# A change to a kernel

A Trainium2 kernel in Tile for eight cores. Each change is traced through the code before it is run; then its result is given, and at the end why.

## The inputs

From the reference program:

~~~python
D_MODEL = 1024
BATCH = 1
SEQ = 256
DEPTH = 2
N_MEM = 256
N_MIXERS = 2
N_CONV_LAYERS = (DEPTH + 1) // 2
N_NSA_LAYERS = DEPTH // 2
CONV_WIDTH = 3
NSA_HEADS = 16
NSA_HEAD_DIM = D_MODEL // NSA_HEADS
NSA_KV_GROUPS = 4
NSA_HPG = NSA_HEADS // NSA_KV_GROUPS
CMP_BLOCK = 32
CMP_STRIDE = 16
CMP_HIDDEN = 2 * NSA_HEAD_DIM
SEL_BLOCK = 64
SEL_TOPK = 16
SEL_FORCE = 1.0e4
WINDOW = 512
Q_BLOCK = 128
XATTN_HEADS = 4
XATTN_HEAD_DIM = 128
XATTN_WIDTH = XATTN_HEADS * XATTN_HEAD_DIM
MIX_WIDTH = D_MODEL + XATTN_WIDTH
CONV_IN_WIDTH = 3 * D_MODEL + XATTN_WIDTH
NSA_IN_WIDTH = (NSA_HEADS * NSA_HEAD_DIM + 6 * NSA_KV_GROUPS * NSA_HEAD_DIM
                + 3 * NSA_HEADS + XATTN_WIDTH)
FFN_HIDDEN = ((8 * D_MODEL + 3 * 256 - 1) // (3 * 256)) * 256
REL_BUCKETS = 32
REL_MAX_DIST = 128
RMS_EPS = 1e-6
NEG = -1e30
kernel_name = "hybrid_shortconv_nsa_interleaved"
_drawn_inputs = setup_float32
def setup_float32(seed: int = 0) -> dict:
    key = jax.random.key(0)
    ks = jax.random.split(key, 24)
    nrm = lambda k, shape, fan_in: jax.random.normal(k, shape, jnp.float32) * (fan_in ** -0.5)
    gain = lambda k, shape: 1.0 + 0.1 * jax.random.normal(k, shape, jnp.float32)
    return {
        "x": jax.random.normal(ks[0], (BATCH, SEQ, D_MODEL), jnp.float32),
        "mem": jax.random.normal(ks[1], (BATCH, N_MEM, D_MODEL), jnp.float32),
        "norm_mix_g": gain(ks[2], (DEPTH, D_MODEL)),
        "norm_mem_g": gain(ks[3], (DEPTH, D_MODEL)),
        "norm_ffn_g": gain(ks[4], (DEPTH, D_MODEL)),
        "norm_final_g": gain(ks[5], (D_MODEL,)),
        "w_in_conv": nrm(ks[6], (N_CONV_LAYERS, D_MODEL, CONV_IN_WIDTH), D_MODEL),
        "conv_w": nrm(ks[7], (N_CONV_LAYERS, CONV_WIDTH, D_MODEL), CONV_WIDTH),
        "w_in_nsa": nrm(ks[8], (N_NSA_LAYERS, D_MODEL, NSA_IN_WIDTH), D_MODEL),
        "cmp_pos_k": 0.1 * jax.random.normal(ks[9], (N_NSA_LAYERS, CMP_BLOCK, NSA_HEAD_DIM), jnp.float32),
        "cmp_w1_k": nrm(ks[10], (N_NSA_LAYERS, CMP_BLOCK * NSA_HEAD_DIM, CMP_HIDDEN), CMP_BLOCK * NSA_HEAD_DIM),
        "cmp_w2_k": nrm(ks[11], (N_NSA_LAYERS, CMP_HIDDEN, NSA_HEAD_DIM), CMP_HIDDEN),
        "cmp_pos_v": 0.1 * jax.random.normal(ks[12], (N_NSA_LAYERS, CMP_BLOCK, NSA_HEAD_DIM), jnp.float32),
        "cmp_w1_v": nrm(ks[13], (N_NSA_LAYERS, CMP_BLOCK * NSA_HEAD_DIM, CMP_HIDDEN), CMP_BLOCK * NSA_HEAD_DIM),
        "cmp_w2_v": nrm(ks[14], (N_NSA_LAYERS, CMP_HIDDEN, NSA_HEAD_DIM), CMP_HIDDEN),
        "rel_bias": 0.5 * jax.random.normal(ks[15], (REL_BUCKETS, NSA_HEADS), jnp.float32),
        "w_mem_kv": nrm(ks[16], (DEPTH, D_MODEL, 2 * XATTN_WIDTH), D_MODEL),
        "w_out": nrm(ks[17], (DEPTH, MIX_WIDTH, D_MODEL), MIX_WIDTH),
        "w_ffn_in": nrm(ks[18], (DEPTH, D_MODEL, 2 * FFN_HIDDEN), D_MODEL),
        "w_ffn_out": nrm(ks[19], (DEPTH, FFN_HIDDEN, D_MODEL), FFN_HIDDEN),
    }
def setup_float32(seed=0):
    import zlib
    import numpy as np
    out = dict(_drawn_inputs(seed))
    spreads = {}
    factors = {'norm_mem_g': 5.544,
     'cmp_pos_k': 64.0,
     'cmp_pos_v': 3.762,
     'cmp_w1_k': 4.014,
     'cmp_w2_k': 3.787,
     'rel_bias': 2.959}
    for name, (base, spread) in spreads.items():
        noise = np.random.default_rng([zlib.crc32(name.encode()), seed]).standard_normal(out[name].shape)
        drawn = base * np.exp(spread * noise) if base else spread * noise
        out[name] = __import__('jax').numpy.asarray(drawn.astype(out[name].dtype))
    for name, factor in factors.items():
        out[name] = (out[name] * factor).astype(out[name].dtype)
    return out
def setup_inputs():
    return {k: jnp.asarray(v).astype(jnp.bfloat16) for k, v in setup_float32(0).items()}
~~~

## The kernel

This version passes the check below.

~~~python
import math
import numpy as np
from concourse import mybir, bass
A = mybir.AluOpType
AF = mybir.ActivationFunctionType
bf = mybir.dt.bfloat16
f32 = mybir.dt.float32
NEG = -1e30
EPS = 1e-6
def input_shard_spec():
    return {}
def _onehots():
    n = np.arange(512)
    nf = np.maximum(n, 1).astype(np.float32)
    large = 16 + (np.log(nf / np.float32(16)) / np.float32(math.log(8)) * np.float32(16)).astype(np.int32)
    bucket = np.where(n < 16, n, np.minimum(large, 31))
    fwd = np.zeros((33, 512), np.float32)
    rev = np.zeros((33, 512), np.float32)
    for i in range(512):
        d = i - 256
        fwd[bucket[d] if d >= 0 else 32, i] = 1.0
        d = 255 - i
        rev[bucket[d] if d >= 0 else 32, i] = 1.0
    return np.concatenate([fwd, rev], axis=1)
class _InOrder:
    def __init__(self, tc, eng):
        self._tc, self._eng = tc, eng
    def __getattr__(self, name):
        f = getattr(self._eng, name)
        if not callable(f):
            return f
        def call(*a, **k):
            r = f(*a, **k)
            if hasattr(r, "ins"):
                self._tc.keep_in_program_order(r)
            return r
        return call
def kernel(tc, ins, outs):
    nc = tc.nc
    out = outs[0]
    G = [list(range(8))]
    import ml_dtypes
    oh_dram = nc.inline_tensor(_onehots().astype(ml_dtypes.bfloat16))
    ud = nc.dram_tensor("u_rep", [2, 128, 512], bf)
    with tc.sbuf_pool(name="sb", bufs=1) as P, tc.sbuf_pool(name="wk", bufs=2) as W2, \
            tc.psum_pool(name="ps", bufs=6) as PS, tc.psum_pool(name="pt", bufs=2) as PT:
        sb = lambda shape, dt, name: P.tile(shape, dt, name=name)
        wk = lambda shape, dt, name: W2.tile(shape, dt, name=name)
        bank = lambda: PS.tile([128, 512], f32, name="p")
        tbank = lambda: PT.tile([128, 8, 128], bf, name="t")
        T, V, S, PL, SP = (_InOrder(tc, e) for e in (nc.tensor, nc.vector, nc.scalar, nc.gpsimd, nc.sync))
        mm = T.matmul
        ex = []
        for l in range(4):
            for hf in range(2):
                rcv = sb([128, 8, 128], bf, f"rcv{l}{hf}")
                hT = sb([128, 8, 128], bf, f"hT{l}{hf}")
                ssr = sb([128, 8, 1], f32, f"ssr{l}{hf}")
                snd = sb([128, 8, 128], bf, f"snd{l}{hf}")
                hb = sb([128, 128], bf, f"hb{l}{hf}")
                ssb = sb([128, 1], f32, f"ssb{l}{hf}")
                ex.append((rcv, hT, ssr, snd, hb, ssb))
        with tc.collective(replica_groups=G, shared_outs=[t[:] for e in ex for t in e[:3]],
                           shared_ins=[t[:] for e in ex for t in e[3:]], sems=24) as cc:
            kp = lambda ap: ap.rearrange("(k p) c -> p k c", p=128)
            def load(name, ap, shape):
                t = sb(shape, bf, name)
                SP.dma_start(out=t[:], in_=ap)
                return t
            x_sb = sb([128, 2, 1024], bf, "x_sb")
            mem_sb = sb([128, 2, 1024], bf, "mem_sb")
            for t, nm in ((mem_sb, "mem"), (x_sb, "x")):
                for hf in range(2):
                    SP.dma_start(out=t[:, hf, :], in_=ins[nm][0, hf * 128:(hf + 1) * 128, :])
            ident = sb([128, 128], bf, "ident")
            PL.memset(ident[:], 1.0)
            PL.affine_select(out=ident[:], in_=ident[:], compare_op=A.is_equal, fill=0.0, base=0,
                             pattern=[[-1, 128]], channel_multiplier=1)
            identf = sb([128, 128], f32, "identf")
            PL.tensor_copy(identf[:], ident[:])
            pid = SP.partition_id()
            pidp = PL.partition_id()
            grows0 = sb([24, 128], bf, "grows0")
            grows = sb([32, 128], bf, "grows")
            grows2 = sb([32, 128], bf, "grows2")
            V.memset(grows[:], 0.0)
            oh = sb([33, 1024], bf, "oh")
            tab = sb([33, 2], bf, "tab")
            V.memset(tab[:], NEG)
            one_ = sb([128, 1], f32, "one_")
            V.memset(one_[:], 1.0)
            S.activation(one_[:], one_[:], AF.Exp)
            grp = pid // 2
            mhalf = sb([128, 4], f32, "mhalf")
            PL.memset(mhalf[:], -0.5)
            PL.memset(mhalf[:, 3:4], -1.0)
            fsc = sb([128, 2], f32, "fsc")
            PL.memset(fsc[:, 0:1], 4.0)
            PL.memset(fsc[:, 1:2], 2.0)
            nsc = sb([128, 3], f32, "nsc")
            PL.memset(nsc[:, 0:1], 1.0)
            PL.memset(nsc[:, 1:2], 4.0)
            PL.memset(nsc[:, 2:3], 128.0)
            ones = sb([128, 1], bf, "ones")
            PL.memset(ones[:], 1.0)
            vp = sb([128, 258], f32, "vp")
            PL.memset(vp[:, 0:2], 0.0)
            S.dma_start(out=grows0[0:8, :], in_=ins["norm_mix_g"][0].rearrange("(k p) -> k p", p=128))
            S.dma_start(out=grows0[8:24, :], in_=ins["norm_mem_g"].rearrange("l (k p) -> (l k) p", p=128))
            def load_wkv(l):
                t = sb([128, 8, 192], bf, f"wkv{l}")
                wm = kp(ins["w_mem_kv"][l])
                SP.dma_start(out=t[:, :, 0:128], in_=wm[:, :, bass.ds(grp * 128, 128)])
                SP.dma_start(out=t[:, :, 128:192], in_=wm[:, :, bass.ds(pid * 64 + 512, 64)])
                return t
            def load_wo(l):
                wt_ = load(f"wot{l}", ins["w_out"][l, bass.ds(pid * 128, 128), :], [128, 1024])
                wm_ = load(f"wom{l}", ins["w_out"][l, bass.ds(pid * 64 + 1024, 64), :], [64, 1024])
                return wt_, wm_
            def load_wi(l, gu):
                wf = kp(ins["w_ffn_in"][l])
                SP.dma_start(out=wfi[l][:, :, gu * 352:gu * 352 + 352], in_=wf[:, :, bass.ds(pid * 352 + 2816 * gu, 352)])
            def load_wfo(l):
                SP.dma_start(out=wfo[l][:, 0:2, :], in_=ins["w_ffn_out"][l, bass.ds(pid * 352, 256), :].rearrange("(k p) c -> p k c", p=128))
                SP.dma_start(out=wfo[l][0:96, 2, :], in_=ins["w_ffn_out"][l, bass.ds(pid * 352 + 256, 96), :])
            wns = kp(ins["w_in_nsa"][0])
            def load_wn_kv(ids):
                for i in ids:
                    dst = {0: 128, 1: 192, 2: 256, 4: 320, 3: 512, 5: 576}[i]
                    SP.dma_start(out=wn[:, :, dst:dst + 64], in_=wns[:, :, bass.ds(grp * 64 + 1024 + i * 256, 64)])
            def load_w1(i):
                nm = "kv"[i]
                SP.dma_start(out=w1[:, i], in_=ins[f"cmp_w1_{nm}"][0].rearrange("(j p) c -> p j c", p=128))
                for a in range(2):
                    SP.dma_start(out=w2[:, i, a, :], in_=ins[f"cmp_w2_{nm}"][0])
            def after(*aps):
                SP.keepalive_nop([SP.lower_ap(ap) for ap in aps])
            wcv = kp(ins["w_in_conv"][0])
            wkv = [load_wkv(0)]
            SP.dma_start(out=grows[24:27, :], in_=ins["conv_w"][0, :, bass.ds(pid * 128, 128)])
            SP.dma_start(out=grows[27:29, :], in_=ins["norm_ffn_g"][:, bass.ds(pid * 128, 128)])
            SP.dma_start(out=grows[29:30, :], in_=ins["norm_mix_g"][1:2, bass.ds(pid * 128, 128)])
            SP.dma_start(out=grows[30:31, :], in_=ins["norm_final_g"][bass.ds(pid * 128, 128)].unsqueeze(0))
            SP.dma_start(out=tab[0:32, :], in_=ins["rel_bias"][:, bass.ds(pid * 2, 2)])
            SP.dma_start(out=oh[:], in_=oh_dram[:])
            wq0 = load("wq0", wcv[:, :, bass.ds(grp * 128 + 3072, 128)], [128, 8, 128])
            wB = sb([128, 3, 8, 128], bf, "wB")
            for i in (0, 1, 2):
                SP.dma_start(out=wB[:, i], in_=wcv[:, :, bass.ds(pid * 128 + i * 1024, 128)])
            wo = [load_wo(0), None]
            xcol = load("xcol", ins["x"][0, :, bass.ds(pid * 128, 128)].rearrange("(k p) c -> p k c", p=128), [128, 2, 128])
            wfi = [sb([128, 8, 704], bf, f"wfi{l}") for l in range(2)]
            wfo = [sb([128, 3, 1024], bf, f"wfo{l}") for l in range(2)]
            wn = sb([128, 8, 646], bf, "wn")
            wgate = sb([128, 8, 48], bf, "wgate")
            wnd = [t[:, i, :].rearrange("p (k c) -> p k c", k=8) for t in (x_sb, mem_sb) for i in range(2)]
            w1 = sb([128, 2, 16, 128], bf, "w1")
            w2 = sb([128, 2, 2, 64], bf, "w2")
            wkv.append(load_wkv(1))
            load_wi(0, 0)
            load_wi(0, 1)
            SP.dma_start(out=grows2[0:16, :], in_=ins["cmp_pos_k"][0].rearrange("(j a) d -> j (a d)", a=2))
            SP.dma_start(out=grows2[16:32, :], in_=ins["cmp_pos_v"][0].rearrange("(j a) d -> j (a d)", a=2))
            def loads_ffn0():
                after(ex[1][3][:])
                load_wfo(0)
                after(ex[0][5][:])
                SP.dma_start(out=wn[:, :, 0:128], in_=wns[:, :, bass.ds(pid * 128, 128)])
            def loads_ffn0b():
                after(ex[1][5][:])
                load_wn_kv((2, 4, 0, 1))
                SP.dma_start(out=wn[:, :, 384:512], in_=wns[:, :, bass.ds(grp * 128 + 2608, 128)])
                load_wn_kv((3, 5))
                SP.dma_start(out=wgate[:], in_=wns[:, :, 2560:2608])
            def loads_nsa():
                after(ex[3][5][:])
                load_w1(0)
                load_w1(1)
                wo[1] = load_wo(1)
                load_wi(1, 0)
                load_wi(1, 1)
                load_wfo(1)
            def sumsq(src, dst, use_act):
                junk = wk([128, 1024], bf, "junk")
                if use_act:
                    S.activation(junk[:], src, AF.Square, accum_out=dst)
                else:
                    V.tensor_tensor_reduce(out=junk[:], in0=src, in1=src, scale=1.0, scalar=0.0,
                                           op0=A.mult, op1=A.add, accum_out=dst)
            def rms2(ss, r):
                V.tensor_scalar(ss[:], ss[:], 1.0 / 1024, EPS, op0=A.mult, op1=A.add)
                PL.tensor_tensor(r[:], ss[:], mhalf[:, 0:2], op=A.pow)
            def warm(n):
                p = bank()
                for _ in range(n):
                    mm(p[:, 0:128], lhsT=ident[:], rhs=ident[:], start=True, stop=True)
            tg = tbank()
            T.transpose(tg[:, 0, 0:24], grows0[:], ident[0:24, 0:24])
            gT = sb([128, 32], f32, "gT")
            gT1 = sb([128, 8], f32, "gT1")
            V.tensor_copy(gT[:, 0:24], tg[:, 0, 0:24])
            posT = sb([128, 32], bf, "posT")
            def gains_late():
                tg = tbank()
                T.transpose(tg[:, 0, 0:32], grows[0:32, :], ident[0:32, 0:32])
                V.tensor_copy(gT1[:], tg[:, 0, 24:32])
            def pos_late():
                tg = tbank()
                T.transpose(tg[:, 0, 0:32], grows2[:], ident[0:32, 0:32])
                S.copy(posT[:], tg[:, 0, 0:32])
            BT = [sb([128, 256], bf, f"BT{h}") for h in range(2)]
            Bc = sb([128, 2, 2, 16], f32, "Bc")
            PL.memset(Bc[:], NEG)
            vmask = sb([128, 1], f32, "vmask")
            PL.memset(vmask[:], 1.0)
            PL.affine_select(out=vmask[:], in_=vmask[:], compare_op=A.is_ge, fill=0.0, base=-31,
                             pattern=[[0, 1]], channel_multiplier=1)
            rm = sb([128, 2], f32, "rm")
            rx = sb([128, 2], f32, "rx")
            ssm = sb([128, 2], f32, "ssm")
            ssx = sb([128, 2], f32, "ssx")
            memT = sb([128, 8, 256], bf, "memT")
            hn0 = sb([128, 8, 256], bf, "hn0")
            for hf in range(2):
                sumsq(mem_sb[:, hf, :], ssm[:, hf:hf + 1], True)
            for hf in range(2):
                sumsq(x_sb[:, hf, :], ssx[:, hf:hf + 1], True)
            for hf in range(2):
                t = tbank()
                for k in range(8):
                    T.transpose(t[:, k, :], mem_sb[:, hf, k * 128:(k + 1) * 128], ident[:])
                V.tensor_copy(memT[:, :, hf * 128:(hf + 1) * 128], t[:])
            rms2(ssm, rm)
            def x_T(hf):
                t = tbank()
                for k in range(8):
                    T.transpose(t[:, k, :], x_sb[:, hf, k * 128:(k + 1) * 128], ident[:])
                return t
            def x_scale(hf, t):
                V.tensor_tensor(hn0[:, :, hf * 128:(hf + 1) * 128], t[:], gT[:, 0:8].unsqueeze(2).to_broadcast([128, 8, 128]), op=A.mult)
            def fold_kv(l, act=0):
                for k in range(8):
                    g = gT[:, 8 + 8 * l + k:9 + 8 * l + k]
                    if l:
                        PL.tensor_scalar(wkv[l][:, k, :], wkv[l][:, k, :], g, None, op0=A.mult)
                    elif k < 8 - act:
                        V.tensor_scalar(wkv[l][:, k, :], wkv[l][:, k, :], g, None, op0=A.mult)
                    else:
                        S.activation(wkv[l][:, k, :], wkv[l][:, k, :], AF.Copy, scale=g)
            def xattn_kv(l):
                kT = sb([128, 2, 256], bf, f"xkT{l}")
                vN = sb([128, 2, 64], bf, f"xvN{l}")
                kn = wk([128, 2, 2, 128], bf, "kn")
                yield kT, vN, kn
                for m in range(2):
                    p = bank()
                    for k in range(8):
                        mm(p[:, 0:192], lhsT=memT[:, k, m * 128:(m + 1) * 128],
                           rhs=wkv[l][:, k, :], start=k == 0, stop=k == 7)
                    S.activation(kn[:, 0, m, :], p[:, 0:128], AF.Copy, scale=rm[:, m:m + 1])
                    S.activation(vN[:, m, :], p[:, 128:192], AF.Copy, scale=rm[:, m:m + 1])
                    V.scalar_tensor_tensor(kn[:, 1, m, :], in0=p[:, 0:128], scalar=rm[:, m:m + 1],
                                           in1=kn[:, 0, m, :], op0=A.mult, op1=A.subtract)
                    yield
            def xattn_kT(kv):
                kT, vN, kn = kv
                t = tbank()
                for i in range(2):
                    for m in range(2):
                        T.transpose(t[:, i * 2 + m, :], kn[:, i, m, :], ident[:])
                V.tensor_copy(kT[:].rearrange("p a b -> p (a b)"), t[:, 0:4, :].rearrange("p a b -> p (a b)"))
            SC = 128 ** -0.5
            def xattn(qT, kv, dst, psc):
                kT, vN, _ = kv
                p = bank()
                mm(p[:, 0:256], lhsT=qT[0], rhs=kT[:, 0, :], start=True, stop=False)
                mm(p[:, 0:256], lhsT=qT[0], rhs=kT[:, 1, :], start=False, stop=False)
                mm(p[:, 0:256], lhsT=qT[1], rhs=kT[:, 0, :], start=False, stop=True)
                m = wk([128, 1], f32, "xm")
                V.reduce_max(m[:], p[:, 0:256], axis=mybir.AxisListType.X)
                V.tensor_scalar(m[:], m[:], psc, -1.0, op0=A.mult, op1=A.mult)
                yield
                pr = wk([128, 256], bf, "xp")
                sm = wk([128, 1], f32, "xsum")
                S.activation(pr[:], p[:, 0:256], AF.Exp, bias=m[:], scale=psc, accum_out=sm[:])
                V.reciprocal(sm[:], sm[:])
                V.tensor_scalar(pr[:], pr[:], sm[:], None, op0=A.mult)
                yield
                t = tbank()
                for i in range(2):
                    T.transpose(t[:, i, :], pr[:, i * 128:(i + 1) * 128], ident[:])
                pT = wk([128, 2, 128], bf, "xpT")
                S.copy(pT[:], t[:, 0:2, :])
                p = bank()
                for i in range(2):
                    mm(p[0:64, 0:128], lhsT=vN[:, i, :], rhs=pT[:, i, :], start=i == 0, stop=i == 1)
                S.copy(dst, p[0:64, 0:128])
            sem_i = [0]
            def bcast(dst, src, **kw):
                sem = cc.sems[sem_i[0]]
                sem_i[0] += 1
                n = cc.remote_dma_broadcast_einops(dst[:], src[:], remote_sem=sem, **kw)
                cc.wait_inc(sem, n, acquire=[dst[:]])
            hres = sb([128, 256], f32, "hres")
            GC = (3, 5, 4, 6)
            def send(l, hf, p0, p1):
                snd = ex[l * 2 + hf][3]
                S.copy(snd[:, 0:4, :].rearrange("p a b -> p (a b)"), p0[:])
                V.tensor_copy(snd[:, 4:8, :].rearrange("p a b -> p (a b)"), p1[:])
                bcast(ex[l * 2 + hf][0], snd, rearrange="R p S f -> S p R f")
            def reduce(l, hf):
                rcv, hT, ssr, snd, hb, ssb = ex[l * 2 + hf]
                p = bank()
                hr = hres[:, hf * 128:(hf + 1) * 128]
                mm(p[:, 0:128], lhsT=identf[:], rhs=hr, start=True, stop=False)
                for j in range(8):
                    mm(p[:, 0:128], lhsT=ident[:], rhs=rcv[:, j, :], start=False, stop=j == 7)
                V.tensor_scalar(hb[:], p[:, 0:128], gT1[:, GC[l]:GC[l] + 1], None, op0=A.mult)
                bcast(hT, hb, repeat="R p f -> S p R f")
                sq = wk([128, 128], bf, "sq")
                S.activation(sq[:], p[:, 0:128], AF.Square)
                if l < 3:
                    V.tensor_copy(hr, p[:, 0:128])
                yield
                p = bank()
                mm(p[:, 0:1], lhsT=sq[:], rhs=ones[:], start=True, stop=True)
                V.tensor_scalar(ssb[:], p[:, 0:1], 1.0 / 1024, EPS / 8, op0=A.mult, op1=A.add)
                bcast(ssr, ssb, repeat="R p f -> S p R f")
                yield
            def rstat(l, hf, sc, ex_col, n):
                u = wk([128, 1], f32, "u")
                V.reduce_sum(u[:], ex[l * 2 + hf][2][:].rearrange("p a b -> p (a b)"), axis=mybir.AxisListType.X)
                r = wk([128, 3], f32, "r3")
                if sc is None:
                    PL.tensor_tensor(r[:, 0:1], u[:], mhalf[:, 0:1], op=A.pow)
                else:
                    u3 = wk([128, 3], f32, "u3")
                    V.tensor_scalar(u3[:, 0:n], sc, u[:], None, op0=A.mult)
                    PL.tensor_tensor(r[:, 0:n], u3[:, 0:n], mhalf[:, ex_col:ex_col + n], op=A.pow)
                return r
            def mix_out(l, hf, tok, mo, wo):
                ps = [bank(), bank()]
                for s_, w, first in ((mo, wo[1], True), (tok, wo[0], False)):
                    for j in range(8):
                        mm(ps[j // 4][:, (j % 4) * 128:(j % 4 + 1) * 128], lhsT=w[:, j * 128:(j + 1) * 128],
                           rhs=s_, start=first and j % 4 == 0, stop=not first and j % 4 == 3)
                send(l, hf, ps[0], ps[1])
            apad = [sb([128, 384], bf, f"apad{i}") for i in range(2)]
            for a_ in apad:
                PL.memset(a_[:, 352:384], 0.0)
            def ffn(l, hf, lay):
                wi, wo = wfi[lay], wfo[lay]
                hT = ex[(l - 1) * 2 + hf][1]
                pg, pu = bank(), bank()
                for k in range(8):
                    mm(pg[:, 0:352], lhsT=hT[:, k, :], rhs=wi[:, k, 0:352], start=k == 0, stop=k == 7)
                rh = rstat(l - 1, hf, fsc[:], 2, 2)
                yield
                for k in range(8):
                    mm(pu[:, 0:352], lhsT=hT[:, k, :], rhs=wi[:, k, 352:704], start=k == 0, stop=k == 7)
                th = wk([128, 352], f32, "th")
                S.activation(th[:], pg[:, 0:352], AF.Tanh, scale=rh[:, 0:1])
                V.scalar_tensor_tensor(th[:], in0=th[:], scalar=1.0, in1=pg[:, 0:352], op0=A.add, op1=A.mult)
                a = apad[hf]
                V.scalar_tensor_tensor(a[:, 0:352], in0=th[:], scalar=rh[:, 1:2], in1=pu[:, 0:352], op0=A.mult, op1=A.mult)
                yield
                t = tbank()
                for i in range(3):
                    T.transpose(t[:, i, :], a[:, i * 128:i * 128 + 128], ident[:])
                aT = wk([128, 3, 128], bf, "aT")
                V.tensor_copy(aT[:], t[:, 0:3, :])
                yield
                ps = [bank(), bank()]
                for j in range(8):
                    for i, n in ((0, 128), (1, 128), (2, 96)):
                        mm(ps[j // 4][:, (j % 4) * 128:(j % 4 + 1) * 128], lhsT=wo[0:n, i, j * 128:(j + 1) * 128],
                           rhs=aT[0:n, i, :], start=i == 0, stop=i == 2)
                send(l, hf, ps[0], ps[1])
                yield
                yield from reduce(l, hf)
            tokT = sb([128, 256], bf, "tokT")
            qT0 = sb([128, 2, 256], bf, "qT0")
            moT = [sb([64, 256], bf, f"moT{l}") for l in range(2)]
            cw = gT1[:, 0:3]
            kvs = [None, None]
            def bias_tables():
                for h in range(2):
                    p = bank()
                    mm(p[:], lhsT=tab[:, h:h + 1].to_broadcast([33, 128]), rhs=oh[:, 512:1024], start=True, stop=True)
                    u = wk([128, 512], bf, "urep")
                    S.mul(u[:], p[:], 8.0)
                    SP.dma_start(out=ud[h], in_=u[:])
                p = bank()
                for hf in range(2):
                    for c in range(7 if hf == 0 else 15):
                        o = 256 + hf * 128 - (16 * c + 31)
                        mm(p[:, hf * 32 + c * 2:hf * 32 + c * 2 + 2], lhsT=oh[:, o:o + 128], rhs=tab[:], start=True, stop=True)
                for hf in range(2):
                    n = 7 if hf == 0 else 15
                    S.copy(Bc[:, hf, :, 0:n], p[:, hf * 32:hf * 32 + 2 * n].rearrange("p (c h) -> p h c", h=2))
            def bias_back():
                for h in range(2):
                    src = ud[h].rearrange("a b -> (a b)")[127:127 + 128 * 511].rearrange("(a b) -> a b", b=511)[:, 0:256]
                    SP.dma_start(out=BT[h][:], in_=src)
            psc = sb([128, 2], f32, "psc")
            R1 = sb([128, 256], f32, "R1")
            R2 = sb([128, 256], f32, "R2")
            t0, t1 = x_T(0), x_T(1)
            x_scale(0, t0)
            fold_kv(0, 4)
            x_scale(1, t1)
            rms2(ssx, rx)
            V.tensor_scalar(psc[:], rx[:], SC, None, op0=A.mult)
            kv_ = xattn_kv(0)
            kvs[0] = next(kv_)
            for _ in kv_:
                pass
            fold_kv(1)
            def chan_proj(w):
                p = bank()
                for k in range(8):
                    mm(p[:, 0:256], lhsT=w[:, k, :], rhs=hn0[:, k, :], start=k == 0, stop=k == 7)
                return p[:, 0:256]
            p = chan_proj(wq0)
            S.copy(qT0[:, 0, :], p)
            V.tensor_tensor(qT0[:, 1, :], p, qT0[:, 0, :], op=A.subtract)
            xattn_kT(kvs[0])
            gains_late()
            p = bank()
            for hf in range(2):
                mm(p[:, hf * 128:(hf + 1) * 128], lhsT=rx[:, hf:hf + 1].to_broadcast([128, 128]), rhs=identf[:], start=True, stop=True)
            S.copy(R1[:], p[:, 0:256])
            S.activation(R2[:], p[:, 0:256], AF.Square)
            xa = [xattn((qT0[:, 0, hf * 128:hf * 128 + 128], qT0[:, 1, hf * 128:hf * 128 + 128]), kvs[0],
                        moT[0][:, hf * 128:hf * 128 + 128], psc[:, hf:hf + 1]) for hf in range(2)]
            cS = sb([128, 256], f32, "cS")
            bS = sb([128, 256], f32, "bS")
            cv = sb([128, 256], f32, "cv")
            next(xa[0])
            next(xa[1])
            p = chan_proj(wB[:, 0])
            V.tensor_tensor(bS[:], p, R1[:], op=A.mult)
            next(xa[0])
            next(xa[1])
            p = chan_proj(wB[:, 1])
            V.tensor_tensor(cS[:], p, R2[:], op=A.mult)
            p = chan_proj(wB[:, 2])
            for x_ in xa:
                for _ in x_:
                    pass
            V.tensor_tensor(vp[:, 2:258], p, cS[:], op=A.mult)
            V.tensor_scalar(cv[:], vp[:, 0:256], cw[:, 0:1], None, op0=A.mult)
            V.scalar_tensor_tensor(cv[:], in0=vp[:, 1:257], scalar=cw[:, 1:2], in1=cv[:], op0=A.mult, op1=A.add)
            V.scalar_tensor_tensor(cv[:], in0=vp[:, 2:258], scalar=cw[:, 2:3], in1=cv[:], op0=A.mult, op1=A.add)
            V.tensor_tensor(tokT[:], bS[:], cv[:], op=A.mult)
            bias_tables()
            bias_back()
            t = tbank()
            for hf in range(2):
                T.transpose(t[:, hf, :], xcol[:, hf, :], ident[:])
            S.copy(hres[:], t[:, 0:2, :].rearrange("p a b -> p (a b)"))
            hcon = sb([128, 5], f32, "hcon")
            hconB = sb([128, 2, 8], f32, "hconB")
            def pos_const():
                p = bank()
                for i in range(2):
                    for j in range(16):
                        mm(p[:, i:i + 1], lhsT=w1[:, i, j, :], rhs=posT[:, i * 16 + j:i * 16 + j + 1], start=j == 0, stop=j == 15)
                V.tensor_copy(hconB[:], p[:, 0:2].unsqueeze(2).to_broadcast([128, 2, 8]))
                ht = wk([128, 1], f32, "ht")
                S.activation(ht[:], hconB[:, 0, 0:1], AF.Tanh, scale=0.5)
                V.scalar_tensor_tensor(hcon[:, 4:5], in0=ht[:], scalar=1.0, in1=hconB[:, 0, 0:1], op0=A.add, op1=A.mult)
            QK = sb([128, 5, 256], bf, "QK")
            kvD = sb([128, 2, 258], bf, "kvD")
            vN = sb([128, 2, 128], bf, "vN")
            PL.memset(kvD[:, :, 0:1], 0.0)
            PL.memset(kvD[:, :, 256:258], 0.0)
            hmk = sb([128, 16], bf, "hmk")
            PL.memset(hmk[:], 0.0)
            hmv = sb([128, 2, 32], bf, "hmv")
            PL.memset(hmv[:], 0.0)
            Vc = [sb([64, 128], bf, f"Vc{i}") for i in range(2)]
            Pc = [sb([128, 2, 32], bf, f"Pc{i}") for i in range(2)]
            for i in range(2):
                PL.memset(Vc[i][:], 0.0)
                PL.memset(Pc[i][:], 0.0)
            tok1 = sb([128, 256], bf, "tok1")
            def nsa(hf):
                sl = slice(hf * 128, (hf + 1) * 128)
                c0 = 1 + hf * 128
                hT = ex[2 + hf][1]
                def chan(p, i, w):
                    for k in range(8):
                        mm(p[:, i * 128:(i + 1) * 128], lhsT=w(k), rhs=hT[:, k, :], start=k == 0, stop=k == 7)
                twice = lambda o: lambda k: wnd[o // 64][:, k, :]
                r = rstat(1, hf, nsc[:], 0, 3)
                yield
                pq, pR = bank(), bank()
                R = wk([128, 128], f32, "Rn")
                def rows():
                    mm(pR[:, 0:128], lhsT=r[:, 0:1].to_broadcast([128, 128]), rhs=identf[:], start=True, stop=True)
                    S.copy(R[:], pR[:, 0:128])
                if hf:
                    rows()
                chan(pq, 0, twice(0))
                chan(pq, 1, twice(64))
                chan(pq, 2, lambda k: wn[:, k, 256:384])
                if not hf:
                    rows()
                V.tensor_tensor(QK[:, 0:3, sl], pq[:, 0:384].rearrange("p (a b) -> p a b", a=3),
                                R[:].unsqueeze(1).to_broadcast([128, 3, 128]), op=A.mult)
                yield
                pk = bank()
                chan(pk, 0, twice(128))
                chan(pk, 1, twice(192))
                for a in range(2):
                    V.tensor_tensor(kvD[a * 64:a * 64 + 64, :, c0 - a:c0 - a + 128],
                                    pk[a * 64:a * 64 + 64, 0:256].rearrange("p (a b) -> p a b", a=2),
                                    R[a * 64:a * 64 + 64].unsqueeze(1).to_broadcast([64, 2, 128]), op=A.mult)
                yield
                p1, px = bank(), bank()
                for k in range(8):
                    mm(p1[:, 0:134], lhsT=hT[:, k, :], rhs=wn[:, k, 512:646], start=k == 0, stop=k == 7)
                chan(px, 0, lambda k: wn[:, k, 384:512])
                gth = wk([128, 6], f32, "gth")
                S.activation(vN[:, hf, :], p1[:, 0:128], AF.Copy, scale=r[:, 0:1])
                S.activation(gth[:], p1[:, 128:134], AF.Tanh, scale=r[:, 1:2])
                S.copy(QK[:, 3, sl], px[:, 0:128])
                V.tensor_tensor(QK[:, 4, sl], px[:, 0:128], QK[:, 3, sl], op=A.subtract)
                PL.tensor_scalar(gth[:], gth[:], 0.5, 0.5, op0=A.mult, op1=A.add)
                if hf == 0:
                    PL.tensor_scalar(gth[:, 0:2], gth[:, 0:2], vmask[:], None, op0=A.mult)
                yield
                b0 = 0 if hf == 0 else 7
                nk = 128 * (hf + 1)
                pS = [bank(), bank()]
                for b in range(2):
                    for h in range(2):
                        hp = slice(b * 64, b * 64 + 64)
                        mm(pS[b][:, h * 256:h * 256 + nk], lhsT=QK[hp, h, sl], rhs=QK[hp, 2, 0:nk], start=True, stop=True)
                mx = wk([128, 6], f32, "mx")
                sm = wk([128, 6], f32, "sm")
                L = wk([128, 2, 2, 256], f32, "L")
                Lc = wk([128, 2, 16], f32, "Lc")
                Pr = wk([128, 2, 2, 256], bf, "Pr")
                Pcx = wk([128, 2, 16], f32, "Pcx")
                for b in range(2):
                    for h in range(2):
                        ci = 2 + b * 2 + h
                        V.tensor_tensor_reduce(out=L[:, h, b, 0:nk], in0=pS[b][:, h * 256:h * 256 + nk], in1=BT[h][:, 256 - nk:256],
                                               scale=1.0, scalar=-3e38, op0=A.add, op1=A.max, accum_out=mx[:, ci:ci + 1])
                    V.tensor_scalar(mx[:, 2 + 2 * b:4 + 2 * b], mx[:, 2 + 2 * b:4 + 2 * b], -0.125, None, op0=A.mult)
                yield
                xa = xattn((QK[:, 3, sl], QK[:, 4, sl]), kvs[1], moT[1][:, sl], r[:, 2:3])
                next(xa)
                yield
                for b in range(2):
                    for h in range(2):
                        ci = 2 + b * 2 + h
                        S.activation(Pr[:, h, b, 0:nk], L[:, h, b, 0:nk], AF.Exp, bias=mx[:, ci:ci + 1], scale=0.125, accum_out=sm[:, ci:ci + 1])
                    yield
                next(xa)
                yield
                for _ in xa:
                    pass
                yield
                p = bank()
                for i in range(2):
                    for j in range(16):
                        st = 1 + 16 * b0 + 2 * j
                        nb = 8 if hf else 7
                        mm(p[:, i * 8:i * 8 + nb], lhsT=w1[:, i, j, :],
                           rhs=kvD[:, i, st:st + 16 * (nb - 1) + 1:16], start=i == 0 and j == 0, stop=False)
                p3 = p[:, 0:16].rearrange("p (a b) -> p a b", a=2)[:, :, 0:nb]
                mm(p3, lhsT=identf[:], rhs=hconB[:, :, 0:nb], start=False, stop=True)
                hth = wk([128, 2, 8], f32, "hth")
                S.activation(hth[:, :, 0:nb], p3, AF.Tanh, scale=0.5)
                hx = wk([128, 2, 8], f32, "hx")
                V.scalar_tensor_tensor(hx[:, :, 0:nb], in0=hth[:, :, 0:nb], scalar=1.0, in1=p3, op0=A.add, op1=A.mult)
                V.tensor_scalar(hmk[:, b0:b0 + nb], hx[:, 0, 0:nb], hcon[:, 4:5], None, op0=A.subtract)
                V.tensor_copy(hmv[:, :, b0:b0 + nb], hx[:, 1, 0:nb].unsqueeze(1).to_broadcast([128, 2, nb]))
                yield
                p = bank()
                mm(p[:, 0:16], lhsT=w2[:, 0].rearrange("p a b -> p (a b)"), rhs=hmk[:], start=True, stop=True)
                mm(p[0:64, 128:256], lhsT=hmv[:].rearrange("p a b -> p (a b)"), rhs=w2[:, 1].rearrange("p a b -> p (a b)"), start=True, stop=True)
                kc2 = wk([128, 16], bf, "kc2")
                S.mul(kc2[:], p[:, 0:16], 1.0 / 32)
                S.mul(Vc[hf][0:16, 0:64], p[0:16, 128:192], 0.5)
                S.mul(Vc[hf][32:48, 64:128], p[32:48, 192:256], 0.5)
                yield
                p = bank()
                for h in range(2):
                    mm(p[:, h * 16:h * 16 + 16], lhsT=QK[:, h, sl], rhs=kc2[:], start=True, stop=True)
                for h in range(2):
                    V.tensor_tensor_reduce(out=Lc[:, h, :], in0=p[:, h * 16:h * 16 + 16], in1=Bc[:, hf, h, :],
                                           scale=1.0, scalar=-3e38, op0=A.add, op1=A.max, accum_out=mx[:, h:h + 1])
                V.tensor_scalar(mx[:, 0:2], mx[:, 0:2], -1.0, None, op0=A.mult)
                for h in range(2):
                    S.activation(Pcx[:, h, :], Lc[:, h, :], AF.Exp, bias=mx[:, h:h + 1], scale=1.0, accum_out=sm[:, h:h + 1])
                yield
                V.reciprocal(sm[:], sm[:])
                V.tensor_tensor(sm[:], sm[:], gth[:], op=A.mult)
                for h in range(2):
                    for b in range(2):
                        ci = 2 + b * 2 + h
                        V.tensor_scalar(Pr[:, h, b, 0:nk], Pr[:, h, b, 0:nk], sm[:, ci:ci + 1], None, op0=A.mult)
                for h in range(2):
                    PL.tensor_scalar(Pc[hf][:, h, 0:16], Pcx[:, h, :], sm[:, h:h + 1], None, op0=A.mult)
                yield
                nb2 = hf + 1
                PrT = wk([128, 8, 128], bf, "PrT")
                tP = tbank()
                for h in range(2):
                    for b in range(2):
                        for i in range(nb2):
                            T.transpose(tP[:, (h * 2 + b) * nb2 + i, :], Pr[:, h, b, i * 128:(i + 1) * 128], ident[:])
                V.tensor_copy(PrT[:, 0:4 * nb2, :], tP[:, 0:4 * nb2, :])
                tC = tbank()
                T.transpose(tC[0:64, 0, :], Pc[hf][:].rearrange("p a b -> p (a b)"), ident[:])
                PcT = wk([64, 128], bf, "PcT")
                S.copy(PcT[:], tC[0:64, 0, :])
                yield
                pO = bank()
                mm(pO[:, 0:128], lhsT=Vc[hf][:], rhs=PcT[:], start=True, stop=False)
                for h in range(2):
                    for b in range(2):
                        for i in range(nb2):
                            mm(pO[h * 64:h * 64 + 64, 0:128], lhsT=vN[:, i, b * 64:b * 64 + 64], rhs=PrT[:, (h * 2 + b) * nb2 + i, :],
                               start=False, stop=b == 1 and i == nb2 - 1)
                V.tensor_copy(tok1[:, sl], pO[:, 0:128])
                yield
                mix_out(2, hf, tok1[:, sl], moT[1][:, sl], wo[1])
                yield
                yield from reduce(2, hf)
            def final(hf):
                r = rstat(3, hf, None, 0, 1)
                hT = ex[6 + hf][1]
                t = tbank()
                for k in range(8):
                    T.transpose(t[:, k, :], hT[:, k, :], ident[:])
                o = wk([128, 1024], bf, "junk")
                tf = t[:].rearrange("p a b -> p (a b)")
                V.tensor_scalar(o[:, 0:512], tf[:, 0:512], r[:, 0:1], None, op0=A.mult)
                S.activation(o[:, 512:1024], tf[:, 512:1024], AF.Copy, scale=r[:, 0:1])
                SP.dma_start(out=out[0, hf * 128:(hf + 1) * 128, :], in_=o[:])
            def half(hf):
                sl = slice(hf * 128, (hf + 1) * 128)
                mix_out(0, hf, tokT[:, sl], moT[0][:, sl], wo[0])
                yield
                yield from reduce(0, hf)
                yield from ffn(1, hf, 0)
                yield from nsa(hf)
                yield from ffn(3, hf, 1)
                final(hf)
                yield
            gens = [half(0), half(1)]
            def run(s):
                for ch in s:
                    if ch.isdigit():
                        warm(int(ch))
                        continue
                    next(gens[0 if ch == "A" else 1], 0)
            run("AB")
            kvs[1] = next(kv_ := xattn_kv(1))
            next(kv_)
            run("A")
            pos_late()
            run("A" "3B")
            loads_ffn0()
            run("ABABA")
            loads_ffn0b()
            for i in range(4):
                PL.tensor_copy(wnd[i].rearrange("p k (a c) -> p k a c", a=2),
                               wn[:, :, i * 64:i * 64 + 64].unsqueeze(2).to_broadcast([128, 8, 2, 64]))
            run("BABB" "3AA")
            next(kv_)
            run("B")
            xattn_kT(kvs[1])
            PL.tensor_copy(wn[:, :, 640:646].rearrange("p k (b h) -> p k b h", h=2),
                           wgate[:].rearrange("p k (b h) -> p k b h", h=16)[:, :, :, bass.ds(pidp * 2, 2)])
            run("A" "BB")
            loads_nsa()
            run("AAAAA" "B" "AA" "B" "A" "BB" "A" "BB")
            pos_const()
            run("A" "B" "AA" "BBB" "A" "BB" "A" "B" "A" "B" "A" "BB" "5" "AA" "6B")
            run("ABABABABB" "5" "AA" "6BB")
            run("AB")
~~~

## The check

Each version is built for the chip and then run in the instruction-level simulator with its race detector on. The run must end, and the outputs must be finite and agree with the reference within bounds. A version can fail by a data race, a semaphore race, a deadlock, NaN or inf, wrong values, a read of memory that it has not written, or a refusal by the build. The simulator fills memory that was never written with NaN and refuses most reads of bytes that still belong to an earlier tile. Tile gives a tile its slot at its first write; tiles of one tag take their slots in the order in which the code first writes them, while other ready work may be reordered; a deadlock over slots is found when the kernel is built.

## Change 1, to the kernel above

~~~diff
--- before.py
+++ after.py
@@ -120,9 +120,11 @@
             def load_wi(l, gu):
                 wf = kp(ins["w_ffn_in"][l])
                 SP.dma_start(out=wfi[l][:, :, gu * 352:gu * 352 + 352], in_=wf[:, :, bass.ds(pid * 352 + 2816 * gu, 352)])
-            def load_wfo(l):
-                SP.dma_start(out=wfo[l][:, 0:2, :], in_=ins["w_ffn_out"][l, bass.ds(pid * 352, 256), :].rearrange("(k p) c -> p k c", p=128))
-                SP.dma_start(out=wfo[l][0:96, 2, :], in_=ins["w_ffn_out"][l, bass.ds(pid * 352 + 256, 96), :])
+            def load_wfo(l, parts=(0, 1)):
+                if 0 in parts:
+                    SP.dma_start(out=wfo[l][:, 0:2, :], in_=ins["w_ffn_out"][l, bass.ds(pid * 352, 256), :].rearrange("(k p) c -> p k c", p=128))
+                if 1 in parts:
+                    SP.dma_start(out=wfo[l][0:96, 2, :], in_=ins["w_ffn_out"][l, bass.ds(pid * 352 + 256, 96), :])
             wns = kp(ins["w_in_nsa"][0])
             def load_wn_kv(ids):
                 for i in ids:
@@ -161,17 +163,23 @@
             load_wi(0, 1)
             SP.dma_start(out=grows2[0:16, :], in_=ins["cmp_pos_k"][0].rearrange("(j a) d -> j (a d)", a=2))
             SP.dma_start(out=grows2[16:32, :], in_=ins["cmp_pos_v"][0].rearrange("(j a) d -> j (a d)", a=2))
-            def loads_ffn0():
-                after(ex[1][3][:])
-                load_wfo(0)
-                after(ex[0][5][:])
-                SP.dma_start(out=wn[:, :, 0:128], in_=wns[:, :, bass.ds(pid * 128, 128)])
-            def loads_ffn0b():
-                after(ex[1][5][:])
-                load_wn_kv((2, 4, 0, 1))
-                SP.dma_start(out=wn[:, :, 384:512], in_=wns[:, :, bass.ds(grp * 128 + 2608, 128)])
-                load_wn_kv((3, 5))
-                SP.dma_start(out=wgate[:], in_=wns[:, :, 2560:2608])
+            def loads_ffn0(i):
+                if i == 0:
+                    after(ex[0][3][:])
+                    load_wfo(0, (1,))
+                    after(ex[1][3][:])
+                    load_wn_kv((2,))
+                elif i == 1:
+                    after(ex[0][5][:])
+                    load_wn_kv((4, 0))
+                else:
+                    after(ex[1][5][:])
+                    load_wfo(0, (0,))
+                    SP.dma_start(out=wn[:, :, 0:128], in_=wns[:, :, bass.ds(pid * 128, 128)])
+                    load_wn_kv((1,))
+                    SP.dma_start(out=wn[:, :, 384:512], in_=wns[:, :, bass.ds(grp * 128 + 2608, 128)])
+                    load_wn_kv((3, 5))
+                    SP.dma_start(out=wgate[:], in_=wns[:, :, 2560:2608])
             def loads_nsa():
                 after(ex[3][5][:])
                 load_w1(0)
@@ -283,6 +291,7 @@
                 pr = wk([128, 256], bf, "xp")
                 sm = wk([128, 1], f32, "xsum")
                 S.activation(pr[:], p[:, 0:256], AF.Exp, bias=m[:], scale=psc, accum_out=sm[:])
+                yield
                 V.reciprocal(sm[:], sm[:])
                 V.tensor_scalar(pr[:], pr[:], sm[:], None, op0=A.mult)
                 yield
@@ -440,8 +449,9 @@
             next(xa[1])
             p = chan_proj(wB[:, 0])
             V.tensor_tensor(bS[:], p, R1[:], op=A.mult)
-            next(xa[0])
-            next(xa[1])
+            for _ in range(2):
+                next(xa[0])
+                next(xa[1])
             p = chan_proj(wB[:, 1])
             V.tensor_tensor(cS[:], p, R2[:], op=A.mult)
             p = chan_proj(wB[:, 2])
@@ -551,18 +561,16 @@
                                                scale=1.0, scalar=-3e38, op0=A.add, op1=A.max, accum_out=mx[:, ci:ci + 1])
                     V.tensor_scalar(mx[:, 2 + 2 * b:4 + 2 * b], mx[:, 2 + 2 * b:4 + 2 * b], -0.125, None, op0=A.mult)
                 yield
-                xa = xattn((QK[:, 3, sl], QK[:, 4, sl]), kvs[1], moT[1][:, sl], r[:, 2:3])
-                next(xa)
-                yield
                 for b in range(2):
                     for h in range(2):
                         ci = 2 + b * 2 + h
                         S.activation(Pr[:, h, b, 0:nk], L[:, h, b, 0:nk], AF.Exp, bias=mx[:, ci:ci + 1], scale=0.125, accum_out=sm[:, ci:ci + 1])
-                    yield
+                    xa = xattn((QK[:, 3, sl], QK[:, 4, sl]), kvs[1], moT[1][:, sl], r[:, 2:3])
                 next(xa)
                 yield
-                for _ in xa:
-                    pass
+                next(xa)
+                yield
+                next(xa)
                 yield
                 p = bank()
                 for i in range(2):
@@ -579,6 +587,9 @@
                 V.scalar_tensor_tensor(hx[:, :, 0:nb], in0=hth[:, :, 0:nb], scalar=1.0, in1=p3, op0=A.add, op1=A.mult)
                 V.tensor_scalar(hmk[:, b0:b0 + nb], hx[:, 0, 0:nb], hcon[:, 4:5], None, op0=A.subtract)
                 V.tensor_copy(hmv[:, :, b0:b0 + nb], hx[:, 1, 0:nb].unsqueeze(1).to_broadcast([128, 2, nb]))
+                yield
+                for _ in xa:
+                    pass
                 yield
                 p = bank()
                 mm(p[:, 0:16], lhsT=w2[:, 0].rearrange("p a b -> p (a b)"), rhs=hmk[:], start=True, stop=True)
@@ -661,27 +672,29 @@
                         continue
                     next(gens[0 if ch == "A" else 1], 0)
             run("AB")
-            kvs[1] = next(kv_ := xattn_kv(1))
-            next(kv_)
+            loads_ffn0(0)
+            run("4A")
+            pos_late()
             run("A")
-            pos_late()
-            run("A" "3B")
-            loads_ffn0()
+            loads_ffn0(1)
+            run("4B")
             run("ABABA")
-            loads_ffn0b()
-            for i in range(4):
+            loads_ffn0(2)
+            for i in (2, 0, 1, 3):
                 PL.tensor_copy(wnd[i].rearrange("p k (a c) -> p k a c", a=2),
                                wn[:, :, i * 64:i * 64 + 64].unsqueeze(2).to_broadcast([128, 8, 2, 64]))
             run("BABB" "3AA")
+            kvs[1] = next(kv_ := xattn_kv(1))
             next(kv_)
             run("B")
+            next(kv_)
             xattn_kT(kvs[1])
             PL.tensor_copy(wn[:, :, 640:646].rearrange("p k (b h) -> p k b h", h=2),
                            wgate[:].rearrange("p k (b h) -> p k b h", h=16)[:, :, :, bass.ds(pidp * 2, 2)])
             run("A" "BB")
             loads_nsa()
-            run("AAAAA" "B" "AA" "B" "A" "BB" "A" "BB")
+            run("AAAAAAA" "B" "A" "B" "A" "BBB")
             pos_const()
-            run("A" "B" "AA" "BBB" "A" "BB" "A" "B" "A" "B" "A" "BB" "5" "AA" "6B")
+            run("A" "B" "A" "B" "A" "B" "AA" "BBBB" "A" "B" "A" "B" "A" "BBB" "5" "AA" "6B")
             run("ABABABABB" "5" "AA" "6BB")
             run("AB")
~~~

### Trace

1. Hunks in order.
 - `load_wfo(l, parts)`: the two DMAs into `wfo[l]` (chunks 0:2, chunk 2) become selectable.
 - `loads_ffn0(i)`: three stages; re-sequences DMAs into `wfo[0]`, `wn`, `wgate` behind `after(...)` on `ex[0][3]`, `ex[1][3]`, `ex[0][5]`, `ex[1][5]`.
 - `xattn`: one more yield, between the Exp and the reciprocal (tags `xm`, `xp`, `xsum`, one `p` bank).
 - Layer 0: `next(xa[0])`, `next(xa[1])` run twice between `wB` products.
 - `nsa`: the early `xa` block goes; both `yield`s of the `for b` Exp loop go; `xa = xattn(...)` stands in the loop; `next(xa)` is spread out; the tail of `xa` moves behind the compression MLP with a new yield.
 - Driver: new run strings, `xattn_kv(1)` moved later, `wnd` copies in order (2, 0, 1, 3).

2. `load_wfo`. `load_wfo(1)` uses the default `(0, 1)`, so both parts load. For layer 0, stage 0 loads part 1 and stage 2 loads part 0. Together they cover `wfo[0][:, 0:2]` and `wfo[0][0:96, 2]`, all that `ffn` reads with `n` of 128, 128, 96.

3. `loads_ffn0` pieces of `wn`: stage 0 brings index 2 (256:320); stage 1 brings 4 (320:384) and 0 (128:192); stage 2 brings 0:128, index 1 (192:256), 384:512, 3 (512:576), 5 (576:640) and `wgate`. With 640:646 from the Pool copy, all 646 columns have a writer.

4. Calls of `half`, counted by yields: 1 is `mix_out(0)`; 2 and 3 are `reduce`; 4 is `pg`; 5 is `pu` and `a`; 6 is `aT`; 7 is `send`; 8 and 9 are `reduce`; 10 is the first part of `nsa`.

 Do the `after` nops name written tiles? Stage 0 follows A1 and B1, which write `snd`. Stage 1 follows A3, which writes `ex[0][5]`. Stage 2 follows `run("4B")` (B2) and `ABABA` (A4, B3, A5, B4, A6), and B3 writes `ex[1][5]`. All are written. Part 0 of `wfo[0]` comes before A7, its first reader.

5. `wnd` copies. `wnd[2]` takes `wn` 128:192 into `mem_sb` half 0, whose last readers (`memT` transposes and the sum of squares) come far earlier in program order; `x_sb` likewise. `wnd[i]` still takes columns `i * 64`, so the loop order changes no value. All four source ranges have DMAs issued before, and these are tracked writes.

6. Layer 0 `xattn`. There are three yields now: after the max, after Exp, after scaling. The driver takes one step each, then two each, then drains. Both generators hold `xm`, `xp`, `xsum` at once: two tiles each against `bufs=2`. Score banks number two, plus the projection bank: within six. The drain writes `moT[0]` before A1 reads it.

7. `xattn_kv(1)`. `next` creates the tiles, a second `next` does m = 0 after A9, `run("B")` gives B8, a third does m = 1, then `xattn_kT`. `wkv[1]` was folded earlier by `fold_kv(1)`. The first reader of `kvs[1]` is in the scores of `xattn` in `nsa`, reached after B10. Written first.

8. `nsa` yields in the new text: call 10 `rstat`; 11 `pq`; 12 `pk`; 13 `p1`, `px`; 14 scores into `L`; 15 all four Exps and the first `next(xa)`; 16 `next(xa)`; 17 `next(xa)`; 18 the compression MLP (closed by the added yield); 19 the rest of `xa`; 20 `kc2`; 21 `Lc`; 22 `sm`; 23 `PrT`; 24 `pO`; 25 `mix_out`; 26 and 27 `reduce`.

 Building `xa` twice in the loop is harmless: an unstarted generator issues nothing, and the second replaces the first.

9. Does this count match the driver? Before the change, the MLP was call 20 (separate yields for the early `xa`, b = 0 and b = 1, then two `xa` parts), and A19 was the last A before `pos_const()`. After the change, each half has 1 + 2 + 6 + 18 + 6 + 1 = 34 calls.

 The driver gives A: 10 up to `loads_nsa`, then 7 + 1 + 1 = 9, then 10, then 6, then 1, making 36. So it steps two times more than the generator yields. `next(..., 0)` swallows the surplus without error, so the mismatch alone breaks nothing. It does mean that every part after call 15 comes two steps earlier than the string assumes.

10. What crosses a boundary because of that? The string after `loads_nsa()` is `"AAAAAAA" "B" "A" "B" "A" "BBB"`: A11 to A17, B11, A18, B12, A19, B13 to B15. Then `pos_const()`.

 A18 is the compression MLP of half 0. It issues `mm(p3, lhsT=identf[:], rhs=hconB[:, :, 0:nb], start=False, stop=True)` with `nb = 7`, and `V.tensor_scalar(hmk[:, b0:b0 + nb], hx[:, 0, 0:nb], hcon[:, 4:5], None, op0=A.subtract)`.

11. Who writes `hconB` and `hcon` before A18? `hconB` is created by `sb([128, 2, 8], f32, "hconB")` with no memset. Its only writer is `V.tensor_copy(hconB[:], ...)` inside `pos_const`. `hcon[:, 4:5]` is written only by the last line of `pos_const`. The only call of `pos_const` comes after A19. Both reads therefore precede the first write in program order.

12. Can dependency tracking turn that round? Dependencies follow the order in which instructions are traced: a read traced earlier and a write traced later form a write-after-read, which keeps the write behind the read. `T` and `V` are also kept in program order by `_InOrder`. So the matmul meets `hconB` with nothing written, on every schedule. The `w1` operands are fine, since `loads_nsa` comes before A18.

 Could the NaN merely spread to an output? The refusal of unwritten memory applies at the read, or the tile has no slot yet, since a slot comes at the first write. Either stops before values are compared. Whether the builder itself objects to a read without a slot cannot be told from the printed lines.

13. Remaining places. B18 falls after `pos_const`: B15 is the last B before it. Half 1 reads `QK[:, 2, 0:256]` at B14 after A11, and `vN` after A13. The `nsa` score bank is freed by the Exp at call 16, and A19 drains `xa` before B15 starts the other one. `moT[1]` is written at call 19 and read at call 25. No second fault shows.

14. Weighing. The loading stages, the layer 0 interleaving and the later `xattn_kv(1)` hold. The fault is the removal of the two yields of the Exp loop while the driver string still counts them: the MLP of half 0 runs at A18, ahead of `pos_const()`, and reads `hconB` and `hcon` before anything wrote them. It is certain on every schedule. The forecast is a read of never-written memory; the chief alternative is that the build stops on the tile without a slot.

Verdict before the run: it reads memory that it has not written, or goes out of bounds (chance of passing: 4 in 100).

### Result

The version read memory that it had not written, or went out of bounds.

~~~text
concourse.bass_interp.WorkerFailure: Worker process crashed during simulation: 1 (exit code 1), 2 (exit code 1), 3 (exit code 1), 4 (exit code 1), 5 (exit code 1), 6 (exit code 1), 7 (exit code 1), 8 (exit code 1)
Worker 1 raised RuntimeError: Attempt to read data for sbuf tensor hconB_508 (id: 128) accessed memory that's uninitialized
(The other workers' errors are in this exception's `raised`, and on stderr.)
~~~

## Trying a fix

Steps 9 to 11 found this fault: worker 1's message names hconB_508, the tile that p3's matmul reads at A18, before pos_const(). A repair can return the Exp loop's two yields, which the driver's 36 calls per half still count; the MLP then moves to A20.

~~~diff
--- before.py
+++ after.py
@@ -566,5 +566,6 @@
                         ci = 2 + b * 2 + h
                         S.activation(Pr[:, h, b, 0:nk], L[:, h, b, 0:nk], AF.Exp, bias=mx[:, ci:ci + 1], scale=0.125, accum_out=sm[:, ci:ci + 1])
-                    xa = xattn((QK[:, 3, sl], QK[:, 4, sl]), kvs[1], moT[1][:, sl], r[:, 2:3])
+                    yield
+                xa = xattn((QK[:, 3, sl], QK[:, 4, sl]), kvs[1], moT[1][:, sl], r[:, 2:3])
                 next(xa)
                 yield
~~~

The MLP falls at call 20, and pos_const() runs after A19 and B15, so hconB and hcon are written first for both halves. final becomes call 36, the last of each string. Across yields only the pg and xattn score banks stay live, far below six, and the two-buffer tags hold one tile per half. A22 reads hmk before B20 rewrites part of it. The remaining risk is a fault in the re-staged loads that the crash hid; it looks small. Chance of passing: 93 in 100.

The patched version passed the check.

The run confirms that, with both loop yields back, the patched version passes the check; it was not run on a chip. It cures the fault by moving the MLP from call 18 back to call 20, and the two yields also bring the count to the driver's 36. The two yields were not the only possible repair: a call of `pos_const()` between `loads_nsa()` and A18 would also put the writes first (not run). It gives up the Exps of both `b` in one call and the first `next(xa)` at call 15. The loading stages and the other hunks passed only together, so none is proven alone. `next(..., 0)` would still hide a wrong count.

## Why change 1 failed

The code and the message give the rule: bytes of a tile read before any instruction that writes them is issued are uninitialized, and tracking later writes cannot help. The order here rests on the step count and on where the driver calls `pos_const()`. In the passing kernel the `yield` inside `for b in range(2)` kept the MLP at A20, behind `pos_const()`.

A chip's result would be harmed too (not run): whatever bytes lay in `hconB` would enter `p3`, then `hmk` and `hmv`.

The trace in hindsight. The forecast was right, by the true cause. Steps 9 to 11 decided it, on the call list of step 8, and they hold.

Step 13 says "The nsa score bank is freed by the Exp at call 16". That fits only the bank that `xattn` takes within `nsa`. The two `pS` banks are last read by `tensor_tensor_reduce` into `L` at call 14. The finding does not depend on it.

The result settles the doubt left open in step 12: the program was built, and the simulator refused the read. The patched version passed, so the hunks that it keeps showed no second fault under this check; the rest of the order with 34 calls was never run to its end.

To carry over. When a change moves or drops a `yield` in generators driven by hand-written step strings, recount each generator's steps against the strings. Then check that every tile written by code between the runs is written before the step that reads it.
